# A change to a kernel

A Trainium2 kernel in Tile. Each change is traced through the code before it is run; then its result is given, and at the end why.

## The inputs

From the reference program:

~~~python
D_MODEL = 1024
BATCH = 1
SEQ = 256
DEPTH = 1
D_MIX = D_MODEL
N_GROUPS = 4
GROUP_W = D_MIX // N_GROUPS
A_HEADS = 4
A_QK_DIM = GROUP_W // A_HEADS // 2
A_V_DIM = 2 * A_QK_DIM
B_HEADS = 4
B_HEAD_DIM = GROUP_W // B_HEADS
MOBA_BLOCK = 256
MOBA_TOPK = 3
C_HEADS = 4
C_V_DIM = GROUP_W // C_HEADS
C_K_DIM = C_V_DIM // 2
GLA_RANK = 16
GLA_TAU = 16.0
GLA_CHUNK = 64
D_WIDTH = GROUP_W
D_BLOCKS = 4
D_BLOCK_DIM = D_WIDTH // D_BLOCKS
CONV_W = 4
LRU_C = 8.0
N_EXPERTS = 32
TOP_K = 4
D_FF = D_MODEL
SWIGLU_ALPHA = 1.702
SWIGLU_LIMIT = 7.0
MOE_BLOCK = 128
Q_BLOCK = 128
EPS = 1e-6
A_Q = A_HEADS * 2 * A_QK_DIM
A_K = A_HEADS * 2 * A_QK_DIM
A_V = A_HEADS * A_V_DIM
B_Q = GROUP_W
B_K = GROUP_W
B_V = GROUP_W
C_Q = C_HEADS * C_K_DIM
C_K = C_HEADS * C_K_DIM
C_V = C_HEADS * C_V_DIM
C_G = GLA_RANK
C_R = C_HEADS * C_V_DIM
D_X = D_WIDTH
D_G = D_WIDTH
D_IN = A_Q + A_K + A_V + B_Q + B_K + B_V + C_Q + C_K + C_V + C_G + C_R + D_X + D_G
DEPTH_2 = 2
SSD_EXPAND = 2
def setup_inputs(seed=0):
    out = dict(first_inputs(seed))
    for name, value in second_inputs(seed + 1).items():
        if name != "x":
            out[name + "_2"] = value
    return out
def setup_inputs(seed=0):
    import zlib
    import numpy as np
    out = dict(_drawn_inputs(seed))
    spreads = {}
    factors = {'a_q_gain': 4.051,
     'a_k_gain': 4.673,
     'a_lam_k1': 3.68,
     'a_lam_q2': 200.0,
     'a_out_gain': 3.04,
     'b_q_gain': 8.0,
     'b_k_gain': 8.0,
     'c_b_g': 3.78,
     'c_out_gain': 4.027,
     'd_conv_b': 2.675,
     'd_b_a': 30.257,
     'd_b_x': 8.0,
     'router_b': 2.974,
     'exp_b_up': 8.0,
     'exp_b_down': 8.0,
     'ffn1_post_g_2': 3.593,
     'mix_post_g_2': 2.726,
     'ssd_d_2': 4.616,
     'ssd_norm_g_2': 3.051,
     's5_lambda_re_2': 64.0,
     's5_lambda_im_2': 24.496,
     's5_b_re_2': 34.368,
     's5_b_im_2': 35.064,
     's5_c_re_2': 34.488,
     's5_c_im_2': 34.488,
     's5_log_step_2': 25.68,
     'ffn2_pre_g_2': 4.119,
     'ffn2_post_g_2': 16.505}
    for name, (base, spread) in spreads.items():
        noise = np.random.default_rng([zlib.crc32(name.encode()), seed]).standard_normal(out[name].shape)
        drawn = base * np.exp(spread * noise) if base else spread * noise
        out[name] = __import__('jax').numpy.asarray(drawn.astype(out[name].dtype))
    for name, factor in factors.items():
        out[name] = (out[name] * factor).astype(out[name].dtype)
    return out
~~~

## The kernel

This version passes the check below. Parts that the changes do not touch are left out, as marked.

~~~python
import math
from contextlib import ExitStack, contextmanager
import numpy as np
import concourse.bacc as bacc
import concourse.bass as bass
import concourse.tile as tile
from concourse import mybir
from concourse.bass_utils import run_bass_kernel_spmd
F32 = mybir.dt.float32
F32R = mybir.dt.float32r
I32 = mybir.dt.int32
AF = mybir.ActivationFunctionType
ALU = mybir.AluOpType
P = 128
T = 256
KD = 8
EPS = 1e-6
def dram_ap(t, offset, dims):
    return bass.AP(tensor=t.tensor, offset=t.offset + offset, ap=[list(d) for d in dims])
# ... lines 20 to 23 left out
        self.tiles = tiles
# ... lines 25 to 33 left out
        self.count, self.table = 0, None
# ... lines 35 to 56 left out
    def written(self, a, by=None):
# ... lines 58 to 64 left out
    def mark(self, a, end, by=None):
# ... lines 66 to 95 left out
class Engine:
    def __init__(self, engine, cost, clocks):
        self.engine, self.cost, self.clocks, self.clock = engine, cost, clocks, 0.0
    def __getattr__(self, name):
        f, c = getattr(self.engine, name), self.clocks
        def call(out, *args, **kw):
# ... lines 102 to 116 left out
            c.count += 1
# ... lines 118 to 123 left out
class Thread:
    def __init__(self, gen, ready, lab, small):
        self.gen, self.wait, self.done, self.ready, self.lab, self.small = gen, 0, False, ready, lab, small
    def step(self):
        if self.done:
            return
        try:
            r = next(self.gen)
            self.wait = r or 0
        except StopIteration:
            self.done = True
class Core:
    EARLY, SOON, MORE, POOL, ACT, PLAIN, LEAN = 0.7, 0.0, 2.0, 2.0, 1.0, -2.0, 0.5
# ... lines 137 to 143 stand in the diff
    pages, hold = None, False
    lab = "k"
    def __init__(self, nc, tc, ctx, ins, outs, off):
        nc = Clocks(nc)
        self.nc, self.tc, self.a, self.o, self.voff = nc, tc, ins, outs, off
        pool = lambda name, **k: ctx.enter_context(tc.tile_pool(name=name, bufs=1, **k))
        self.sb, self.ps_pool = pool("sb"), pool("ps", space=bass.MemoryType.PSUM)
# ... lines 151 to 153 left out
        self.srcs, self.keys, self.order = [], [], []
        self.raws, self.halves, self.uses, self.rings = {}, {}, {}, {}
        self.room = dict(raw=self.NRAW, ps=8)
        self.du = self.sh = self.sl = self.uh = 0
# ... lines 158 to 163 left out
    def phase(self, raws, halves, n4, n2, n1, end):
        self.end, self.last = end, sum(u < end for u in self.order)
        self.NRAWX = self.room["rawx"] = raws
        self.room.update(p4=n4, p2=n2, ps=8)
        self.NHALF, self.NP4, self.NP2, self.NP1 = halves, n4, n2, n1
        with self.tc.tile_pool(name=f"pages{n4}", bufs=1) as self.pages:
            yield
        self.pages = None
    def t(self, shape, tag, bufs=1, dt=F32):
        self.n += 1
        pool = self.sb if tag in self.KEEP or self.pages is None else self.mid if tag in self.MID else self.pages
        tile = pool.tile(list(shape), dt, name=f"{self.lab}_{tag}_{self.n}", tag=tag, bufs=bufs)
        self.nc.reuse(tile, self.rings.setdefault((id(pool), tag), []), bufs)
        return tile
    def p4(self, shape, dt=F32):
        return self.t(shape, "p4", self.NP4, dt)
    def p2(self, shape, dt=F32):
        return self.t(shape, "p2", self.NP2, dt)
    def p1(self, shape=(P, T), dt=F32):
        return self.t(shape, "p1", self.NP1, dt)
    def fm(self, n=2, dt=F32):
        return FM([self.p4([P, 4, T], dt) for _ in range(n)])
    def psum(self):
        self.n += 1
        tile = self.ps_pool.tile([P, 512], F32, name=f"{self.lab}_ps_{self.n}", tag="ps", bufs=8)
        self.nc.reuse(tile, self.rings.setdefault("ps", []), 8)
        return tile
    def scratch(self, shape, tag):
        self.n += 1
        return self.dr.tile(list(shape), F32, name=f"{tag}_{self.n}", tag=f"{tag}_{self.n}")
    def vec(self, name):
        off, n = self.voff[name]
        return self.vecs[:, off:off + n]
    def consts(self):
        nc = self.nc
        q = nc.gpsimd
        self.ident = self.t([P, P], "ident")
        q.memset(self.ident, 1.0)
        q.affine_select(self.ident, self.ident, pattern=[[1, P]], base=0, channel_multiplier=-1, compare_op=ALU.is_equal, fill=0.0)
        self.causal = self.t([P, P], "causal")
        q.memset(self.causal, 1.0)
        q.affine_select(self.causal, self.causal, pattern=[[1, P]], base=0, channel_multiplier=-1, compare_op=ALU.is_ge, fill=0.0)
        for name, val, shape in (("ones_d", 1.0 / 1024.0, [P, P]), ("ones_g", 1.0 / 512.0, [P, P]), ("eps", EPS, [P, 1]), ("one", 1.0, [P, 1]),
                                 ("one32", 1.0, [32, P])):
            t = self.t(shape, name)
# ... lines 209 to 216 stand in the diff
        for key, src, *use in items:
            self.keys.append(key)
            self.srcs.append(src)
            if use:
                self.uses[len(self.keys) - 1] = use[0]
            else:
                self.order.append(len(self.keys) - 1)
    def load(self):
        while self.du < len(self.srcs) and not self.hold:
            own = self.room["rawx"] and self.du < self.end
            if not own and not self.room["raw"]:
                break
            tag = "rawx" if own else "raw"
            self.room[tag] -= 1
            raw = self.t([P, 2048], tag, self.NRAWX if own else self.NRAW)
            self.nc.sync.dma_start(raw, self.srcs[self.du])
            self.raws[self.du] = raw, tag
            self.du += 1
    def load_to(self, unit):
        self.load()
        while self.du <= unit:
# ... lines 238 to 247 left out
    def use_up(self, unit):
        while self.uses and min(self.uses) <= unit:
# ... lines 250 to 254 left out
    def half_tag(self):
        own = self.sh < 2 * self.last and self.sh % self.NHALF >= 4
        return ("x", self.NHALF - 4, self.pages) if own else ("", 4, self.sb)
# ... lines 258 to 285 left out
    def split_high(self):
        u, i = self.order[self.sh // 2], self.sh % 2
        self.load_to(u)
        x, n, _ = self.half_tag()
# ... lines 290 to 305 left out
    def half(self, key, held=1):
# ... lines 307 to 312 left out
    def spawn(self, gen, wait=0, small=False):
        c = self.nc
        th = Thread(gen, c.end if self.stepping else c.tensor.clock, self.lab, small)
        th.wait = wait
        self.threads.insert(sum(t.small for t in self.threads) if small else len(self.threads), th)
        return th
# ... lines 319 to 331 left out
        lab, now, self.later = self.lab, self.later, []
# ... lines 333 to 339 left out
        self.lab = lab
# ... lines 341 to 345 left out
        c, lab = self.nc, self.lab
        n, c.end, self.stepping, self.lab = c.count, 0.0, True, th.lab
        th.step()
        th.lab, self.lab, self.stepping = self.lab, lab, False
# ... lines 350 to 354 left out
    def tick(self, budget):
        if self.static:
            self.due()
            for th in list(self.threads):
                th.wait -= th.wait > 0
                while not th.done and not th.wait:
# ... lines 361 to 391 left out
    def finish(self, *ths):
        self.rounds(lambda: all(th.done for th in ths), ths)
# ... lines 394 to 398 left out
    def need(self, **n):
        lab = self.lab
        while not self.has(n):
            yield 1
        self.take(n)
        self.lab = lab
# ... lines 405 to 408 left out
    def give(self, **n):
        for k, m in n.items():
            self.room[k] += m
# ... lines 412 to 418 left out
        self.nc.scalar.activation(r, ps, AF.Abs_reciprocal_sqrt, bias=self.eps)
# ... lines 420 to 423 left out
        v.scalar_tensor_tensor(t, ps, EPS, r, op0=ALU.add, op1=ALU.mult)
# ... lines 425 to 428 left out
    def either(self, n, *ins):
        ready = max([self.nc.written(a) for a in ins], default=0.0)
        return self.v if max(self.v.clock, ready) + n * 0.00104 <= max(self.q.clock, ready) + n * 0.00215 else self.q
# ... lines 432 to 444 left out
        self.grab(p2=1)
# ... lines 446 to 450 left out
        self.grab(ps=1)
        return self.psum()
    def mean(self, sqs, ones):
        ps = self.psum()[:, :T]
# ... lines 455 to 457 left out
    def unit_mm(self, key, x, ps, ms=(0, 1)):
# ... lines 459 to 465 left out
class Block2(Core):
# ... lines 467 to 482 left out
    def mixer_units(self, l):
        wi = self.a["win2"]
# ... lines 485 to 498 left out
        ps = self.psum()
        for _ in range(2 * n):
# ... lines 501 to 504 left out
        self.lab = "bnd"
# ... lines 506 to 528 left out
        self.grab(p4=4)
# ... lines 530 to 557 left out
        self.grab(ps=1)
# ... lines 559 to 570 left out
        self.lab = "close"
        banks, sqs = fin
        sqs.append(self.square1(banks[3][:, T:]))
        self.grab(ps=1, p2=4)
# ... lines 575 to 587 left out
    def ffn(self, l, x, banks, gpost, gpre):
        nc, v = self.nc, self.v
        lead, xu, rstd = self.boundary(x, banks, gpost, gpre, "gu")
        self.lab = "ffn"
# ... lines 592 to 627 left out
        acc += [self.bank() for _ in range(4)]
        for i in range(1, 11):
            for j in (2 * i, 2 * i + 1):
                ps = up(j)
                ths.append(self.defer(lambda j=j, ps=ps: act(j, ps)))
            down(i - 1)
        self.give(p4=4)
        self.finish(*ths)
        self.warm_rsqrt(acts[21][0].bitcast(F32))
        ws = [self.half(("dn", 10), i + 1) for i in range(2)]
# ... lines 638 to 644 left out
    def cmul(self, orr, oi, ar, ai, br, bi, t1, t2, v=None):
        v = v or self.either(t1.free_size() * 6)
        v.tensor_mul(t1, ar, br)
        v.tensor_mul(t2, ai, bi)
        yield
        v.tensor_sub(orr, t1, t2)
        v.tensor_mul(t1, ar, bi)
        yield
# ... lines 653 to 665 stand in the diff
        q.dma_start(lr, a["s5_lr"][l])
# ... lines 667 to 687 stand in the diff
        v.tensor_scalar(kk, ph, 1.0 / (2 * math.pi), 12582912.0, op0=ALU.mult, op1=ALU.add)
        v.tensor_scalar_add(kk, kk, -12582912.0)
        c1 = 6.28125
# ... lines 691 to 695 left out
        v.tensor_scalar(ph, ph, pi, -pi, op0=ALU.min, op1=ALU.max)
        th, ex, em, rho = (sm() for _ in range(4))
        yield 1
# ... lines 699 to 704 stand in the diff
        self.lab = "s5b"
        v.tensor_mul(s2, s2, s2)
        v.tensor_scalar(cs, s2, -2.0, 1.0, op0=ALU.mult, op1=ALU.add)
# ... lines 708 to 715 left out
        v.tensor_scalar_add(rho, em, 1.0)
        x1, x2 = kk, n2
        pr, pim = [sm() for _ in range(4)], [sm() for _ in range(4)]
# ... lines 719 to 725 stand in the diff
        v.tensor_mul(den, lr, lr)
        v.tensor_mul(x1, li, li)
        v.tensor_add(den, den, x1)
# ... lines 729 to 845 stand in the diff
            for g in range(2):
                rows = slice(g * 64, g * 64 + 64)
                for ri in range(2):
                    nc.sync.dma_start(LT[ri][rows], dram_ap(ld, ((ri * 2 + g) * 4 * NP + hf * H) * 64, [[NP * 64, 4], [0, 16], [1, H * 64]]))
                    nc.sync.dma_start(BT[ri][rows], dram_ap(a["s5_bt"], (((l * 2 + ri) * 2 + g) * 16 * NP + hf * H) * 64,
                                                            [[0, 4], [NP * 64, 16], [1, H * 64]]))
                for j in range(4):
                    r0 = g * 64 + j * 16
                    nc.sync.dma_start(tp[r0:r0 + 16], dram_ap(kd, hf * H * 32 * 112 + g * 16 * 112 + (3 - j) * 16,
                                                              [[112, 16], [32 * 112, H], [1, 64]]))
# ... lines 856 to 871 stand in the diff
        v, q = self.v, self.q
        while "win" not in s5:
            yield 1
        E, win = s5["E"], s5["win"]
        u2, z = [], []
        self.lab = "s5i"
        for hf in range(2):
            u = self.p4([P, H, 64])
            for g in range(2):
                for j in range(4):
                    r0 = g * 64 + j * 16
                    nc.sync.dma_start(u[r0:r0 + 16], dram_ap(ud, (hf * 512 + g * 16) * T + j * 64, [[T, 16], [32 * T, H], [1, 64]]))
            u2.append(u)
        yield 3
        z = win
        def mm_in(b):
            hf, b4 = divmod(b, 4)
            ps = self.psum().rearrange("p (r a c) -> p r a c", r=2, a=4)
            for i in range(4):
                p = b4 * 4 + i
                for ri in range(2):
                    for g in range(2):
                        rows = slice(g * 64, g * 64 + 64)
                        nc.tensor.matmul(ps[rows, ri, i], win[hf][ri][rows, p], u2[hf][rows, p], start=True, stop=True,
                                         skip_group_check=True)
            return ps
        self.lab = "s5i"
        yield from self.need(ps=1)
        nxt, late = mm_in(0), None
        yield 1
        for b in range(8):
            self.lab = "s5i"
            hf, b4 = divmod(b, 4)
# ... lines 905 to 910 left out
            pp = slice(b4 * 4, b4 * 4 + 4)
            er, ei = E[hf][0][:, pp], E[hf][1][:, pp]
            tmp = self.p2([P, 2, 4, 64])
            t1, t2 = tmp[:, 0], tmp[:, 1]
# ... lines 915 to 929 left out
            if b4 % 2 == 1:
                yield from self.need(p2=1)
                self.lab = "s5i"
                pp = slice(b4 * 4 - 4, b4 * 4 + 4)
# ... lines 934 to 946 left out
                er, ei = E[hf][0][:, pp, c], E[hf][1][:, pp, c]
# ... lines 948 to 960 left out
        self.give(p2=2, p4=4)
        yd = self.scratch([1024, T], "yd")
        for hf in range(2):
            self.lab = "s5o"
            y5 = u2[hf]
            for b in range(2):
# ... lines 967 to 969 left out
                for i in range(8):
                    p = b * 8 + i
                    for step in range(3):
                        for g in range(2):
                            rows = slice(g * 64, g * 64 + 64)
# ... lines 975 to 993 left out
        self.lab = "s5o"
        yf = self.fm()
        for hf in range(2):
            nc.sync.dma_start(yf.tiles[hf], yd[hf * 512:hf * 512 + 512].rearrange("(k p) t -> p k t", p=P))
        yield 3
        self.lab = "s5o"
        res.update(y=(self.fm(dt=F32R), self.fm(dt=F32R)))
# ... lines 1001 to 1004 left out
        self.give(p4=2)
    def ssd_steps(self, l, dps, r, res):
        nc, a, v = self.nc, self.a, self.v
        self.lab = "dt"
# ... lines 1009 to 1012 left out
        self.give(ps=1)
# ... lines 1014 to 1036 left out
        yield from self.need(ps=1)
        self.lab = "dt"
# ... lines 1039 to 1048 left out
        self.give(ps=1)
# ... lines 1050 to 1055 left out
        res.update(tok=tok, dd=dd, acd=acd)
    def ssd_group(self, l, g, xg, zg, res, ybr, there):
# ... lines 1058 to 1061 left out
        yield from self.need(p4=4 + self.SPARE, ps=3)
        self.give(p4=self.SPARE)
        self.lab = "ssd"
# ... lines 1065 to 1084 left out
        self.lab = "ssd"
# ... lines 1086 to 1089 left out
        X = self.p4([P, 2, 8, 64])
# ... lines 1091 to 1096 left out
        self.give(ps=1)
# ... lines 1098 to 1100 left out
        yield from self.need(p2=2, ps=1)
        self.lab = "ssd"
# ... lines 1103 to 1127 left out
        self.lab = "ssd"
        st = self.p2([P, 8, 64])
        nc.scalar.copy(st, sps.rearrange("p (h q) -> p h q", h=8))
        self.give(ps=1)
        yield 1
        self.lab = "ssd"
# ... lines 1134 to 1156 left out
        self.give(p4=5, p2=2)
        yield 1
        yield from self.need(p2=2)
        self.lab = "ssd"
# ... lines 1161 to 1164 left out
        self.lab = "ssd"
        self.give(p2=1)
        yield from self.need(ps=1)
        ms = self.mean([sq], self.ones_g)
        self.give(p2=1)
        yield 1
        self.lab = "ssd"
        r = self.rstd(ms)
        self.give(ps=1)
# ... lines 1174 to 1180 left out
        yield from self.need(p4=2)
        self.lab = "ssd"
# ... lines 1183 to 1186 left out
        self.give(p4=1)
# ... lines 1188 to 1192 left out
        self.lab = "u5"
# ... lines 1194 to 1248 left out
        self.give(p4=4)
# ... lines 1250 to 1310 left out
        self.give(p4=4)
# ... lines 1312 to 1335 left out
        self.give(p4=4)
# ... lines 1337 to 1346 left out
        self.give(p4=4)
        self.finish(*groups)
        self.give(p4=1)
        self.grab(p4=4)
# ... lines 1351 to 1373 left out
        self.give(p4=12)
# ... lines 1375 to 1396 left out
        self.give(p4=4)
# ... lines 1398 to 1401 left out
        s5, build = first or self.s5_start(0)
# ... lines 1403 to 1413 left out
        s5 = {}
# ... lines 1415 to 1419 left out
class Kernel(Block2):
# ... lines 1421 to 1430 left out
    PA, PB, PC = 0, 3, 2
# ... lines 1432 to 1435 left out
        win = [((n, 0), a["win1"][i]) for n, i in self.WIN]
# ... lines 1437 to 1447 left out
    WIN = [("cqk", 6), ("cv", 7), ("cr", 8), ("aq", 0), ("ak", 1), ("av", 2), ("dx", 9), ("dg", 10), ("bq", 3), ("bk", 4), ("bv", 5)]
# ... lines 1449 to 1469 left out
        v.tensor_reduce(self.four, f3, axis=mybir.AxisListType.X, op=ALU.add)
# ... lines 1471 to 1495 left out
        lab, self.lab = self.lab, "ada"
# ... lines 1497 to 1511 left out
        self.lab = lab
# ... lines 1513 to 1534 left out
        lab = self.lab
# ... lines 1536 to 1541 left out
        yield from self.need(ps=2)
# ... lines 1543 to 1550 left out
        self.lab = lab
        rs = []
        for ps in pss:
# ... lines 1554 to 1557 left out
        for x, ps, r, gain, out in zip(xs, pss, rs, gains, outs):
# ... lines 1559 to 1566 left out
        lab = self.lab
        yield
        self.lab = lab
# ... lines 1570 to 1610 left out
        lab = self.lab
        yield from self.need(ps=3)
        self.lab = lab
# ... lines 1614 to 1626 left out
        self.lab = lab
        res = []
        for pr in range(2):
# ... lines 1630 to 1640 left out
        lab = self.lab
        o, sq = self.p2([P, 2, T]), self.p2([P, 2, T])
        for i, ps in enumerate(pss):
# ... lines 1644 to 1646 left out
        self.lab = lab
# ... lines 1648 to 1651 left out
        self.lab = lab
# ... lines 1653 to 1656 left out
        self.give(ps=3)
# ... lines 1658 to 1669 left out
        self.lab = "aa"
# ... lines 1671 to 1674 left out
        self.lab = "aa"
# ... lines 1676 to 1716 left out
        self.lab = "aa"
        yield from self.out_norm(oa, og, [(y[0][i], y[1][i]) for i in range(2)])
    def attn_b(self, qk, vb, y):
        nc, v = self.nc, self.v
        self.lab = "ab"
        qn, kn = self.p2([P, 2, T]), self.p2([P, 2, T])
        yield from self.headnorm(qk, (self.vec("bqg"), self.vec("bkg")), self.blk64, (qn, kn))
        self.lab = "ab"
        wb, mx, sc = {}, {}, 64 ** -0.5
        yield from self.need(ps=4)
        self.lab = "ab"
        ps = {j: self.scores(qn, kn, 4, 64, j) for j in (1, 0)}
# ... lines 1729 to 1743 left out
        self.lab = "ab"
        ob = yield from self.attn_av(wb, vb)
        for pr in range(2):
# ... lines 1747 to 1750 left out
        self.give(ps=3)
    def gla(self, qk, vc, gl, wg2, rg, y):
        nc, v, q = self.nc, self.v, self.q
        yield from self.need(ps=1)
        self.lab = "gla"
# ... lines 1756 to 1760 left out
        self.give(ps=1)
        yield from self.log1pexp(gy, ge, gu, gw_)
        self.lab = "gla"
        v.scalar_tensor_tensor(gy, gy, 0.0, gw_, op0=ALU.min, op1=ALU.subtract)
        v.tensor_scalar_mul(gy, gy, 1.0 / 16.0)
        seg, bc = self.p1(), self.p1()
        q.memset(seg, 1.0)
        q.memset(seg.rearrange("p (c t) -> p c t", c=4)[:, :, 0:1], 0.0)
        v.tensor_tensor_scan(bc, seg, gy, 0.0, op0=ALU.mult, op1=ALU.add)
# ... lines 1770 to 1773 left out
        eb, kd = self.p1(), self.p1()
# ... lines 1775 to 1781 left out
        self.lab = "gla"
# ... lines 1783 to 1839 left out
        yield from self.need(ps=2)
        self.lab = "gla"
        kps = self.psum()
# ... lines 1843 to 1857 left out
        self.lab = "gla"
# ... lines 1859 to 1861 left out
        self.give(ps=2)
# ... lines 1863 to 1865 left out
        yield from self.need(ps=3)
        self.lab = "gla"
        res = []
        for pr in range(2):
            ps = self.psum()[:, :T]
            for hh in range(2):
# ... lines 1872 to 1877 left out
                for c in range(1, 4):
                    nc.tensor.matmul(o[:, c * 64:c * 64 + 64], st[rows, c - 1], qin[rows, c * 64:c * 64 + 64], start=False, stop=c == 3,
                                     skip_group_check=True, tile_position=(hd * 32, hh * 64))
            res.append(ps)
        yield 1
        self.lab = "gla"
        yield from self.out_norm(res, self.vec("cog"), [(y[0][4 + i], y[1][4 + i]) for i in range(2)], rg[0])
    def lru(self, dx, dg, y):
        nc, v, q = self.nc, self.v, self.q
        self.lab = "lru"
# ... lines 1888 to 1902 left out
        self.lab = "lru"
        v.tensor_copy(sc_[:, 0:2], lam)
        yield from self.log1pexp(sc_[:, 0:2], sc_[:, 2:4], sc_[:, 4:6], sc_[:, 6:8])
        self.lab = "lru"
        v.scalar_tensor_tensor(sc_[:, 0:2], sc_[:, 0:2], 0.0, sc_[:, 6:8], op0=ALU.min, op1=ALU.subtract)
        v.tensor_scalar_mul(sc_[:, 0:2], sc_[:, 0:2], 4.0)
        yield from self.need(ps=2)
        self.lab = "lru"
        gates = []
        for m in range(2):
            ps = self.psum()
            for w in range(2):
                for b in range(2):
                    rows = slice(b * 64, b * 64 + 64)
# ... lines 1917 to 1920 left out
        for m in range(2):
            L, ig = self.p1(), self.p1()
# ... lines 1923 to 1925 left out
        self.give(ps=2)
        yield 1
        e2s = []
        for m in range(2):
            self.lab = "lru"
            L, ig = st[m]
# ... lines 1932 to 1972 left out
        self.lab = "mix"
# ... lines 1974 to 2019 left out
        def to_sb(name, ps, func=AF.Copy, scale=1.0):
# ... lines 2021 to 2036 left out
        for j, (n, _) in enumerate(self.WIN):
# ... lines 2038 to 2112 left out
    def route(self, lps, meanwhile):
        nc, v = self.nc, self.nc.vector
        NE, NP = self.NE, self.NE // 2
        self.lab = "route"
# ... lines 2117 to 2120 left out
        one = self.t([P, NE], "one_e")
# ... lines 2122 to 2151 left out
        self.lab = "route"
# ... lines 2153 to 2160 left out
        cnt, key, pos, side, irow, junk = (row(f"ro{i}") for i in range(6))
# ... lines 2162 to 2165 left out
        v.tensor_reduce(pos, cmp, axis=mybir.AxisListType.X, op=ALU.add)
        v.tensor_scalar(side, pos, NP - 0.5, None, op0=ALU.is_gt)
        v.tensor_scalar(junk, pos, -1.0, NE - 1.0, op0=ALU.mult, op1=ALU.add)
        v.tensor_tensor(irow, pos, junk, op=ALU.min)
        v.scalar_tensor_tensor(pos, irow, 2.0, side, op0=ALU.mult, op1=ALU.add)
        cols = self.t([P, 2], "qcol")
        v.scalar_tensor_tensor(junk, pos, 1.0, self.four, op0=ALU.mult, op1=ALU.mult, accum_out=cols[:, 0:1])
        v.scalar_tensor_tensor(junk, cnt, 1.0, self.four, op0=ALU.mult, op1=ALU.mult, accum_out=cols[:, 1:2])
# ... lines 2174 to 2223 left out
    def route_rest(self):
        v = self.v
        NE, NP = self.NE, self.NE // 2
        caps = self.caps
        over, m8 = self.t([P, NP, 2], "over"), self.t([P, 8], "om8")
# ... lines 2229 to 2237 left out
        self.rd = self.scratch([P, 2, 2, NE], "rd")
        self.rgd = self.scratch([P, 2, NE], "rgd")
        self.nc.gpsimd.dma_start(self.rd, ro)
        self.nc.gpsimd.dma_start(self.rgd, self.sgate.rearrange("p t s i -> p t (s i)"))
    def moe_bias(self, raw):
        nc = self.nc
        self.lab = "ebias"
        hl = self.p4([P, 1024], F32R)
        nc.scalar.copy(hl, raw)
        for r in (32, 96):
            self.q.tensor_sub(hl[r:r + 32], raw[r:r + 32], hl[r:r + 32].bitcast(F32))
        self.bias = hl
    def moe(self, x, ms):
        nc, a = self.nc, self.a
        v = self.v
        NE, NP = self.NE, self.NE // 2
        mm = nc.tensor.matmul
        SP, PE = [mybir.EngineType.SP], [mybir.EngineType.PE]
        self.lab = "moe"
        self.static, self.hold = True, True
        for n in self.MIX:
            delattr(self, n)
        stages = [("up", 0, 0)]
        for p in range(NP):
            stages.append(("up", p, 1))
            if p + 1 < NP:
                stages.append(("up", p + 1, 0))
            stages.append(("down", p, 0))
# ... lines 2266 to 2286 left out
        raw, bd = self.p4([P, 1024]), self.p4([96, 1024])
# ... lines 2288 to 2313 left out
        def prep(p):
# ... lines 2315 to 2325 left out
            tmp = self.p1([P, P])
# ... lines 2327 to 2349 left out
        def gemm(label, p, bank, x, first):
# ... lines 2351 to 2353 left out
            for k in range(KD):
                j = done[0]
                w, c = places[j], k % 2 * 1024
                for g in range(2):
                    cc = slice(c + g * 512, c + g * 512 + 512)
                    for i in range(4):
                        rows = slice(i * 32, i * 32 + 32)
                        m = w[:, i // 3, cc] if i else w[:, bass.ds(s["src"], 1), cc].rearrange("p o c -> p (o c)")
                        mm(bank[g][rows], x(k)[:, rows], m, start=first and k == 0, stop=k == KD - 1, skip_group_check=True,
                           tile_position=(0, i * 32))
# ... lines 2364 to 2400 left out
        def scatter(p, bank):
# ... lines 2402 to 2407 left out
            for m in range(KD):
                self.lab = "scat"
                mm(acc[m // 2][:, (m % 2) * T:(m % 2 + 1) * T], y[:, m * P:(m + 1) * P], s["pT"], start=False, stop=p == NP - 1,
                   skip_group_check=True)
# ... lines 2412 to 2414 left out
        def down(p):
            self.lab = "down"
            bank = [self.psum() for _ in range(2)]
            s = S[p]
            gemm("down", p, bank, lambda k: s["at", k // 4][:, k % 4], True)
            th = self.spawn(scatter(p, bank))
            th.step()
            return th
        def lower_bias():
            self.lab = "moe"
            g3, gT, b3, ps = self.p1([P, 2, 96]), self.p1([96, T], F32R), self.p4([96, 1024], F32R), self.psum()
            v.tensor_copy(g3.rearrange("p t (r e) -> p t r e", r=3), self.gate[:, :, None, :].to_broadcast([P, 2, 3, NE]))
# ... lines 2427 to 2430 left out
            for t in range(2):
                nc.tensor.transpose(ps[:96, t * P:(t + 1) * P], g3[:, t], self.ident)
# ... lines 2433 to 2435 left out
            v.tensor_sub(gT[64:], ps[64:96, :T], gT[64:].bitcast(F32))
            yield 1
            self.lab = "moe"
# ... lines 2439 to 2444 stand in the diff
        self.budget = None
        up(0, 0)
        lb = self.spawn(lower_bias())
        for p in range(NP):
            last = p + 1 == NP
            if not last:
                pr = self.spawn(prep(p + 1), self.PB)
            ac = up(p, 1)
# ... lines 2453 to 2464 stand in the diff
        if self.uh // 2 < len(self.order):
            while self.sh < self.uh + 3:
                self.split_high()
            for _ in range(2):
                self.split_low(self.q)
        self.finish(sc)
        self.busy_pe(self.DM3)
        g2 = self.mod[:, 40:48]
        self.static = False
        for k in range(KD):
            v.scalar_tensor_tensor(x[:, k], acc[k // 2][:, (k % 2) * T:(k % 2 + 1) * T], g2[:, k:k + 1], x[:, k], op0=ALU.mult, op1=ALU.add)
        if self.sl < self.sh:
            self.split_low(v)
        big = nc.values_load(self.left, min_val=0, max_val=T)
        with self.tc.If(big > 0):
            self.overflow(x, hT, g2)
        self.hold = False
    def overflow(self, x, hT, g2):
        nc, a = self.nc, self.a
        v = nc.vector
        mm = nc.tensor.matmul
        for blk in range(2):
            with self.tc.For_i(0, 32, 1) as e:
                ex = nc.values_load(self.eorder[0:1, bass.ds(e, 1)], engines=[mybir.EngineType.SP], min_val=0, max_val=31,
                                    skip_runtime_bounds_check_because="a place in a permutation of 32")
                one = lambda t, *ix: t[(bass.ds(ex, 1),) + ix]
# ... lines 2491 to 2497 left out
                for t in range(2):
                    nc.tensor.transpose(ps[:, t * P:(t + 1) * P], pm[:, t], self.ident)
                for t in range(2):
                    mm(ps[:, T:T + 1], pm[:, t], rg[:, 1, t:t + 1], start=t == 0, stop=t == 1, skip_group_check=True)
# ... lines 2502 to 2506 left out
                for b in range(2):
                    ps = self.psum()
                    for k in range(4):
                        kk = b * 4 + k
                        for t in range(2):
                            mm(ps[:, k * P:(k + 1) * P], hT[t][:, kk * P:(kk + 1) * P], pm[:, t], start=t == 0, stop=t == 1,
                               skip_group_check=True)
# ... lines 2514 to 2518 left out
                def gemm(wname, ix, lhs, bank):
                    for u in range(4):
                        for i in range(2):
                            raw = self.p4([P, 1024])
# ... lines 2523 to 2552 left out
def host_block2(d):
    f = lambda n: np.asarray(d[n + "_2"])
    c = np.ascontiguousarray
    out, vecs, off = {}, [], {}
# ... lines 2557 to 2563 left out
    L = 2
# ... lines 2565 to 2596 left out
def host_block1(d, vecs, off):
# ... lines 2598 to 2616 left out
    def rows(w):
        return w.reshape(8, P, 256).transpose(1, 0, 2).reshape(P, 2048)
    cqk = np.concatenate([p["cq"], p["ck"]], 1)
    out["win1"] = c(np.stack([pair(p["aq"]), pair(p["ak"]), rows(p["av"]), pair(p["bq"]), pair(p["bk"]), rows(p["bv"]),
                              pair(cqk), rows(p["cv"]), pair(p["cr"]), pair(p["dx"]), pair(p["dg"])]))
# ... lines 2622 to 2639 left out
def emit(nc, tc, ctx, ins, outs, off, mode="full"):
    k = Kernel(nc, tc, ctx, ins, outs, off)
    ctx.enter_context(tc.manual_schedule())
    x = k.t([P, KD, T], "h")
    nc.sync.dma_start(x, ins["x"])
    if mode in ("full", "mix1", "b1"):
        k.enqueue(k.block1_units())
        n1 = len(k.keys)
    if mode in ("full", "l1", "b2"):
        k.enqueue(k.block2_units(1 if mode == "l1" else 2))
    if mode in ("full", "mix1", "b1"):
        with k.block("first"):
            with k.phase(2, 4, 13, 15, 30, n1):
                k.ada_load()
# ... lines 2654 to 2657 left out
            if mode != "mix1":
                with k.phase(0, 4, k.NP42, k.NP22, k.NP12, n1):
                    k.moe(x, ms)
    if mode in ("full", "l1", "b2"):
        if mode != "full":
            k.consts()
        with k.block("second"), k.phase(0, 4, 26, 7, 12, len(k.keys)):
# ... lines 2665 to 2668 left out
def build(arrays, off):
    nc = bacc.Bacc("TRN2", target_bir_lowering=False, num_devices=1)
    ins = {n: nc.dram_tensor(n, v.shape, mybir.dt.from_np(v.dtype), kind="ExternalInput").ap() for n, v in arrays.items()}
    out = nc.dram_tensor("out", (P, KD, T), F32, kind="ExternalOutput").ap()
    with tile.TileContext(nc) as tc, ExitStack() as ctx:
        emit(nc, tc, ctx, ins, dict(out=out), off)
    return nc
def kernel(**d):
    arrays, vecs, off = host_block2(d)
    arrays.update(host_block1(d, vecs, off))
# ... lines 2679 to 2683 left out
~~~

## The check

Each version is built for the chip and then run in the instruction-level simulator with its race detector on. The run must end, and the outputs must be finite and agree with the reference within bounds. A version can fail by a data race, a semaphore race, a deadlock, NaN or inf, wrong values, a read of memory that it has not written, or a refusal by the build. The simulator fills memory that was never written with NaN and refuses most reads of bytes that still belong to an earlier tile. Tile gives a tile its slot at its first write; tiles of one tag take their slots in the order in which the code first writes them, while other ready work may be reordered; a deadlock over slots is found when the kernel is built.

## Change 1, to the kernel above

~~~diff
--- before.py
+++ after.py
@@ -137,7 +137,7 @@
     static = False
     FINE, LATE = 2, 1.0
     stepping = False
-    KEEP = ("raw", "whi", "wlo", "ident", "causal", "ones_d", "ones_g", "eps", "one", "one32", "junk", "ident64", "vecs")
+    KEEP = ("raw", "whi", "wlo", "ident", "causal", "ones_d", "ones_g", "eps", "one", "one32", "junk", "id16", "s5_r4", "vecs")
     MID = ("iota", "four", "group", "upper", "ones", "mod", "adaA", "rw", "rb")
     NRAW = 3
     LENT = ()
@@ -209,8 +209,8 @@
             nc.vector.memset(t, val)
             setattr(self, name, t)
         self.junk = self.t([P, 1], "junk")
-        self.ident64 = self.t([P, 64], "ident64")
-        nc.vector.tensor_add(self.ident64, self.ident[:, :64], self.ident[:, 64:])
+        self.id16 = self.t([P, 16], "id16")
+        nc.vector.tensor_reduce(self.id16, self.ident.rearrange("p (a e) -> p e a", e=16), axis=mybir.AxisListType.X, op=ALU.add)
         self.vecs = self.t(self.a["vecs"].shape, "vecs")
         q.dma_start(self.vecs, self.a["vecs"])
     def enqueue(self, items):
@@ -653,13 +653,16 @@
         v.tensor_mul(t2, ai, br)
         v.tensor_add(oi, t1, t2)
         yield
-    def s5_build(self, l, res):
+    def s5_pre(self, l):
         nc, a = self.nc, self.a
         NP, H = 32, 16
         q, v = self.q, self.v
+        count = iter(range(99))
+        t4 = lambda shape: self.t(shape, ("whi", "wlo")[next(count) % 2], 4)
+        t8 = lambda shape: self.t(shape, "raw", self.NRAW)
+        cmul = lambda *p: self.cmul(*p, v=v)
         self.lab = "s5b"
-        yield from self.need(p4=3)
-        small = self.p4([P, 32, NP])
+        small = t4([P, 32, NP])
         free = iter(range(32))
         sm = lambda: small[:, next(free)]
         lr, li, stp, al, ph, kk, sn, s2, cs, nn, n2 = (sm() for _ in range(11))
@@ -667,21 +670,21 @@
         q.dma_start(li, a["s5_li"][l])
         for g in range(2):
             q.dma_start(stp[g * 64:(g + 1) * 64], dram_ap(a["s5_ls"], l * 64 + g, [[0, 64], [2, NP]]))
-        G0 = self.p4([P, 2, NP, 16])
+        G0 = t4([P, 2, NP, 16])
         q.dma_start(G0[:, 0], a["s5_cr"][l])
         q.dma_start(G0[:, 1], a["s5_ci"][l])
-        Bn = self.p4([P, 2, NP, 16])
+        Bn = t4([P, 2, NP, 16])
         q.dma_start(Bn[:, 0], a["s5_br"][l])
         q.dma_start(Bn[:, 1], a["s5_bi"][l])
-        dsk = self.t([P, NP], "s5_dsk")
-        for g in range(2):
-            q.dma_start(dsk[g * 64:g * 64 + 64], dram_ap(a["s5_d"], (l * 2 + g) * 16 * NP, [[0, 4], [NP, 16], [1, NP]]))
-        yield 4
+        dsk = self.t([P, 8], "s5_dsk")
+        for b in range(4):
+            q.dma_start(dsk[b * 32:b * 32 + 32], dram_ap(a["s5_d"], l * 1024 + b, [[NP, 32], [4, 8], [1, 1]]).rearrange("p a o -> p (a o)"))
+        yield 8
         self.lab = "s5b"
         v.tensor_scalar_mul(G0[:, 1], G0[:, 1], -1.0)
         v.tensor_scalar_min(lr, lr, -1e-4)
         nc.scalar.activation(stp, stp, AF.Exp)
-        yield 1
+        yield 2
         self.lab = "s5b"
         v.tensor_mul(al, lr, stp)
         v.tensor_mul(ph, li, stp)
@@ -699,6 +702,7 @@
         nc.scalar.activation(ex, al, AF.Exp)
         yield 2
         nc.scalar.activation(th, al, AF.Tanh, scale=0.5)
+        yield 2
         nc.scalar.activation(sn, ph, AF.Sin)
         nc.scalar.activation(s2, ph, AF.Sin, scale=0.5)
         yield 2
@@ -719,7 +723,7 @@
         v.tensor_mul(pr[0], rho, cs)
         v.tensor_mul(pim[0], rho, sn)
         for k, (x, y) in ((1, (0, 0)), (2, (1, 0)), (3, (1, 1))):
-            yield from self.cmul(pr[k], pim[k], pr[x], pim[x], pr[y], pim[y], x1, x2)
+            yield from cmul(pr[k], pim[k], pr[x], pim[x], pr[y], pim[y], x1, x2)
         nr, den = al, nn
         v.tensor_mul(nr, em, cs)
         v.scalar_tensor_tensor(nr, s2, -2.0, nr, op0=ALU.mult, op1=ALU.add)
@@ -729,117 +733,131 @@
         yield
         v.reciprocal(den, den)
         v.tensor_scalar_mul(li, li, -1.0)
-        L = self.t([P, 2, 4, NP], "s5_L")
+        self.lab = "s5b"
+        L = t4([P, 2, 4, NP])
         qr, qi = L[:, 0, 3], L[:, 1, 3]
-        yield from self.cmul(qr, qi, nr, pim[0], lr, li, x1, x2)
+        yield from cmul(qr, qi, nr, pim[0], lr, li, x1, x2)
         v.tensor_mul(qr, qr, den)
         v.tensor_mul(qi, qi, den)
         for j in range(3):
-            yield from self.cmul(L[:, 0, j], L[:, 1, j], pr[2 - j], pim[2 - j], qr, qi, x1, x2)
+            yield from cmul(L[:, 0, j], L[:, 1, j], pr[2 - j], pim[2 - j], qr, qi, x1, x2)
+        yield 2
         self.lab = "s5b"
         ld = self.scratch([2, 2, 4, NP, 64], "ld")
-        yield 2
-        yield from self.need(ps=1, p4=4)
-        self.lab = "s5b"
         lps = self.psum()
-        lt = self.p1([P, 2, P])
+        lt = t4([P, 2, P])
         for ri in range(2):
             nc.tensor.transpose(lps[:, ri * P:(ri + 1) * P], L[:, ri].rearrange("p j n -> p (j n)"), self.ident)
-        G = [(self.p4([P, H, 4, 16]), self.p4([P, H, 4, 16])) for _ in range(2)]
-        for hf in range(2):
-            pp = slice(hf * H, hf * H + H)
-            cr, nci = G0[:, 0, pp], G0[:, 1, pp]
-            for k in range(4):
-                yield from self.need(p2=1)
-                self.lab = "s5b"
-                tmp = self.p2([P, 2, H, 16])
-                t1, t2 = tmp[:, 0], tmp[:, 1]
-                br = pr[k][:, pp, None].to_broadcast([P, H, 16])
-                bi = pim[k][:, pp, None].to_broadcast([P, H, 16])
-                e = self.either(6 * H * 16)
-                e.tensor_mul(t1, cr, br)
-                e.tensor_mul(t2, nci, bi)
-                e.tensor_add(G[hf][0][:, :, k], t1, t2)
-                e.tensor_mul(t1, nci, br)
-                e.tensor_mul(t2, cr, bi)
-                e.tensor_sub(G[hf][1][:, :, k], t1, t2)
-                self.give(p2=1)
-                yield
         yield 1
         self.lab = "s5b"
         v.tensor_copy(lt, lps[:, :T].rearrange("p (r c) -> p r c", r=2))
-        self.give(ps=1)
         for ri in range(2):
-            nc.sync.dma_start(dram_ap(ld, ri * 2 * 4 * NP * 64, [[64, P], [4 * NP * 64, 2], [1, 64]]), lt[:, ri].rearrange("p (g n) -> p g n", g=2))
-        yield from self.need(p4=3)
-        BB = self.p4([P, NP, 32]), self.p4([P, NP, 32])
+            q.dma_start(dram_ap(ld, ri * 2 * 4 * NP * 64, [[64, P], [4 * NP * 64, 2], [1, 64]]), lt[:, ri].rearrange("p (g n) -> p g n", g=2))
+        BB = t4([P, NP, 32]), t4([P, NP, 32])
         for b in BB:
-            v.memset(b, 0.0)
-        yield
+            q.memset(b, 0.0)
+        yield 2
         for g in range(2):
+            self.lab = "s5b"
             rows = slice(g * 64, g * 64 + 64)
             bc = lambda x: x[rows, :, None].to_broadcast([64, NP, 16])
             dst = [b[rows, :, g * 16:g * 16 + 16] for b in BB]
-            tmp = self.p4([P, 2, NP, 16])
-            yield from self.cmul(dst[0], dst[1], Bn[rows, 0], Bn[rows, 1], bc(qr), bc(qi), tmp[rows, 0], tmp[rows, 1])
-        self.give(p4=2)
+            tmp = t4([P, 2, NP, 16])
+            yield from cmul(dst[0], dst[1], Bn[rows, 0], Bn[rows, 1], bc(qr), bc(qi), tmp[rows, 0], tmp[rows, 1])
+        gd = self.scratch([2, P, 2048], "gd")
+        kt = t4([P, 8, 112])
+        q.memset(kt[:, :, 0:48], 0.0)
+        for hf in range(2):
+            self.lab = "s5b"
+            G = t8([P, 2, H, 4, 16])
+            pp = slice(hf * H, hf * H + H)
+            cr, nci = G0[:, 0, pp], G0[:, 1, pp]
+            tmp = t4([P, 2, 2, H, 16])
+            for k in range(4):
+                self.lab = "s5b"
+                t1, t2 = tmp[:, k % 2, 0], tmp[:, k % 2, 1]
+                br = pr[k][:, pp, None].to_broadcast([P, H, 16])
+                bi = pim[k][:, pp, None].to_broadcast([P, H, 16])
+                v.tensor_mul(t1, cr, br)
+                v.tensor_mul(t2, nci, bi)
+                yield
+                v.tensor_add(G[:, 0, :, k], t1, t2)
+                v.tensor_mul(t1, nci, br)
+                yield
+                v.tensor_mul(t2, cr, bi)
+                v.tensor_sub(G[:, 1, :, k], t1, t2)
+                yield
+            yield 1
+            self.lab = "s5b"
+            q.dma_start(gd[hf], G.rearrange("p r h k c -> p (r h k c)"))
+            kps = self.psum()[:, :T].rearrange("p (a c) -> p a c", c=64)
+            for i in range(H):
+                p = hf * H + i
+                o = kps[32 * (p % 4):32 * (p % 4) + 32, i // 4]
+                for ri in range(2):
+                    nc.tensor.matmul(o[:, 0:16], BB[ri][:, p], G0[:, ri, p], start=ri == 0, stop=ri == 1, skip_group_check=True,
+                                     tile_position=(0, 32 * (p % 4)))
+                for ri in range(2):
+                    nc.tensor.matmul(o[:, 16:64], BB[ri][:, p], G[:, ri, i, 0:3].rearrange("p k c -> p (k c)"),
+                                     start=ri == 0, stop=ri == 1, skip_group_check=True, tile_position=(0, 32 * (p % 4)))
+            yield 1
+            v.tensor_copy(kt[:, hf * 4:hf * 4 + 4, 48:112], kps)
         self.lab = "s5b"
+        tmp = t4([P, 8, 16])
+        v.tensor_tensor(tmp, self.id16[:, None, :].to_broadcast([P, 8, 16]), dsk[:, :, None].to_broadcast([P, 8, 16]), op=ALU.mult)
+        v.tensor_add(kt[:, :, 48:64], kt[:, :, 48:64], tmp)
+        kd = self.scratch([8, P, 112], "kd")
+        q.dma_start(kd.rearrange("a p c -> p a c"), kt)
         r4 = self.t([P, NP], "s5_r4", 2)
         v.tensor_mul(r4, rho, rho)
         v.tensor_mul(r4, r4, r4)
         ur, ui, wr, wi = cs, sn, ph, ex
         for _ in range(2):
-            yield from self.cmul(wr, wi, ur, ui, ur, ui, x1, x2)
+            yield from cmul(wr, wi, ur, ui, ur, ui, x1, x2)
             ur, ui, wr, wi = wr, wi, ur, ui
-        yield from self.need(p4=5)
         self.lab = "s5b"
-        E = [(self.p4([P, H, 64]), self.p4([P, H, 64])) for _ in range(2)]
-        for er, ei in E:
-            v.memset(er[:, :, 0:1], 1.0)
-            v.memset(ei[:, :, 0:1], 0.0)
+        ed = self.scratch([2, P, 2048], "ed")
+        E = [t8([P, 2, H, 64]) for _ in range(2)]
+        for e in E:
+            v.memset(e[:, 0, :, 0:1], 1.0)
+            v.memset(e[:, 1, :, 0:1], 0.0)
         m = 1
         while m < 64:
             for hf in range(2):
-                er, ei = E[hf]
+                self.lab = "s5b"
+                er, ei = E[hf][:, 0], E[hf][:, 1]
                 bc = lambda x: x[:, hf * H:hf * H + H, None].to_broadcast([P, H, m])
-                tmp = self.p4([P, 1024])
+                tmp = t4([P, 1024])
                 t1, t2 = (tmp[:, i * 512:i * 512 + H * m].rearrange("p (a b) -> p a b", b=m) for i in range(2))
-                yield from self.cmul(er[:, :, m:2 * m], ei[:, :, m:2 * m], er[:, :, :m], ei[:, :, :m], bc(ur), bc(ui), t1, t2)
+                yield from cmul(er[:, :, m:2 * m], ei[:, :, m:2 * m], er[:, :, :m], ei[:, :, :m], bc(ur), bc(ui), t1, t2)
             m *= 2
             if m < 64:
-                yield from self.cmul(wr, wi, ur, ui, ur, ui, x1, x2)
+                yield from cmul(wr, wi, ur, ui, ur, ui, x1, x2)
                 ur, ui, wr, wi = wr, wi, ur, ui
-        self.give(p4=2)
-        yield from self.need(ps=1)
         self.lab = "s5b"
-        kps = self.psum().rearrange("p (a c) -> p a c", c=64)
-        for p in range(NP):
-            o = kps[32 * (p % 4):32 * (p % 4) + 32, p // 4]
-            hf, ph_ = divmod(p, H)
+        for hf in range(2):
+            q.dma_start(ed[hf], E[hf].rearrange("p r h m -> p (r h m)"))
+        self.s5_made[l] = dict(ld=ld, gd=gd, kd=kd, ed=ed, r4=r4)
+    def s5_build(self, l, res):
+        nc, a = self.nc, self.a
+        NP, H = 32, 16
+        made = self.s5_made[l]
+        ld, kd = made["ld"], made["kd"]
+        self.lab = "s5b"
+        yield from self.need(p4=8)
+        self.lab = "s5b"
+        G = [[self.p4([P, H, 4, 16]) for _ in range(2)] for _ in range(2)]
+        E = [[self.p4([P, H, 64]) for _ in range(2)] for _ in range(2)]
+        for hf in range(2):
             for ri in range(2):
-                nc.tensor.matmul(o[:, 0:16], BB[ri][:, p], G0[:, ri, p], start=ri == 0, stop=ri == 1, skip_group_check=True,
-                                 tile_position=(0, 32 * (p % 4)))
-            for ri in range(2):
-                nc.tensor.matmul(o[:, 16:64], BB[ri][:, p], G[hf][ri][:, ph_, 0:3].rearrange("p k c -> p (k c)"),
-                                 start=ri == 0, stop=ri == 1, skip_group_check=True, tile_position=(0, 32 * (p % 4)))
-            if p % 4 == 3:
-                yield 1 if p == NP - 1 or p % 16 == 15 else 0
-                self.lab = "s5b"
-        self.give(p4=3)
-        yield from self.need(p4=1)
-        kt = self.p4([P, 8, 112])
-        v.memset(kt[:, :, 0:48], 0.0)
-        v.tensor_copy(kt[:, :, 48:112], kps)
-        self.give(ps=1)
-        kd = self.scratch([8, P, 112], "kd")
-        nc.sync.dma_start(kd.rearrange("a p c -> p a c"), kt)
-        self.give(p4=1)
+                half = slice(ri * 1024, ri * 1024 + 1024)
+                nc.sync.dma_start(E[hf][ri].rearrange("p h m -> p (h m)"), made["ed"][hf, :, half])
+                nc.sync.dma_start(G[hf][ri].rearrange("p h k c -> p (h k c)"), made["gd"][hf, :, half])
         toep, win = [], []
-        yield 4
         for hf in range(2):
+            yield 1
+            yield from self.need(p4=8)
             self.lab = "s5b"
-            pp = slice(hf * H, hf * H + H)
-            yield from self.need(p4=8)
             tp = self.p4([P, H, 64])
             LT = self.p4([P, H, 64]), self.p4([P, H, 64])
             BT = self.p4([P, H, 64]), self.p4([P, H, 64])
@@ -856,16 +874,12 @@
             yield 3
             self.lab = "s5b"
             wr, wi, tmp = (self.p4([P, H, 64]) for _ in range(3))
-            e = self.either(2 * H * 64, tp)
-            e.tensor_mul(tmp, self.ident64[:, None, :].to_broadcast([P, H, 64]), dsk[:, pp, None].to_broadcast([P, H, 64]))
-            e.tensor_add(tp, tp, tmp)
-            w = wr, wi
             for _ in self.cmul(wr, wi, LT[0], LT[1], BT[0], BT[1], wi, tmp):
                 yield
             self.give(p4=3 if hf else 5)
             toep.append(tp)
-            win.append(w)
-        res.update(win=win, toep=toep, G=G, E=E, r4=r4)
+            win.append((wr, wi))
+        res.update(win=win, toep=toep, G=G, E=E, r4=made["r4"])
     def s5_run(self, s5, ud, res):
         nc = self.nc
         H = 16
@@ -2439,6 +2453,11 @@
             acc.extend(self.psum() for _ in range(4))
             for m in range(KD):
                 mm(acc[m // 2][:, (m % 2) * T:(m % 2 + 1) * T], b3[:, m * P:(m + 1) * P], gT, start=m % 2 == 0, stop=False, skip_group_check=True)
+        def matrices():
+            self.s5_made = {}
+            for l in range(2):
+                for r in self.s5_pre(l):
+                    yield max(r or 0, 1)
         acc = []
         for _ in prep(0):
             pass
@@ -2453,12 +2472,14 @@
             if not p:
                 self.finish(lb)
                 self.route_rest()
+                s5 = self.spawn(matrices())
             if not last:
                 self.finish(pr)
                 up(p + 1, 0)
             self.finish(ac)
             self.settle()
             sc = down(p)
+        self.finish(s5)
         self.hold = False
         self.load()
         self.hold = True
~~~

### Trace

1. The hunks in order.
 - `KEEP`: `ident64` goes out, `id16` and `s5_r4` come in (pool `sb`).
 - `consts`: `id16` [P,16] from a `tensor_reduce` over `ident`.
 - `s5_build` becomes `s5_pre`: `small`, `G0`, `Bn`, `L`, `lt`, `BB`, `kt` and the temporaries move to tags `whi`/`wlo` (4 slots each, alternating), and `G`, `E` to `raw` (`NRAW = 3`). `dsk` shrinks to [P,8], and the added yields only space the work.
 - The G, K and E parts are reordered. The skip term D moves from `tp` into `kt`. DRAM scratch `gd`, `ed` is new, `kd` and `ld` stay, and results go to `self.s5_made[l]`.
 - The new `s5_build` reloads G and E into p4 tiles.
 - `moe`: generator `matrices()`, spawned at p = 0 after `route_rest`, finished before the late `self.load()`.

2. `id16` values. `self.ident.rearrange("p (a e) -> p e a", e=16)` gives [128,16,8], and the reduction over X sums a. Element [r,e] is the sum of ident[r, 16a+e], which is 1 exactly when r % 16 == e. r = 0 gives e = 0, r = 37 gives e = 5, r = 127 gives e = 15. The write covers all 16 columns and follows the `ident` writes through Tile's dependency. The output has X removed, shape [P,16]: legal.

3. Does `dsk` hold the right D? The old read was `(l*2+g)*16*NP` + c·NP + p. The new one is l·1024 + b + r·NP + 4a for partition 32b + r. With r = 16g + c this is (2l+g)·512 + c·32 + (4a+b), so p = 4a + b. Entry (partition 32(p%4)+16g+c, column p//4) is D[p,g,c]. For b = 3, r = 31, a = 7 the offset is 1023: in bounds. The four DMAs fill all 128 rows. `rearrange("p a o -> p (a o)")` merges step 4 count 8 with step 1 count 1; the unit dimension carries no stride, so the addresses are unchanged. Whether the helper accepts that merge is not printed.

4. Does moving D to `kt` give the same Toeplitz matrix? `tp` row g·64+j·16+c reads `kd` columns (3−j)·16 .. +64. Its column 16i+e is kt column 48 + 16(i−j) + e. The old term was nonzero at i = j, e = c, which is kt column 48 + c. The new add writes columns 48:64 with id16[r,e]·dsk. At j = 3 the read starts at 0 and column 48+e is its last block; at j = 0 it starts at 48. Both agree.

5. The K matmuls. i = 0: partitions 0..31, column block 0. i = 7 in half 1: p = 23, partitions 96..127, block 1, copied to kt block 5 = 23//4. i = 15: block 3. The copy of 4 blocks per half to columns 48:112 and the memset of 0:48 cover `kt`. PSUM flags: the pair for 0:16 closes before the start for 16:64 in that quadrant clears its bits, so a cleared bit meets no open group. The Trainium skill's PSUM page says `first_mm` clears bits and not data, so the finished 16 columns stay.

6. Do the `whi`/`wlo` slots run out inside `s5_pre`? Creation order alternates. `whi`: small, Bn, lt, BB1, tmp(g=1), tmp(hf=0), the D product. `wlo`: G0, L, BB0, tmp(g=0), kt, tmp(hf=1). At BB1 `whi` holds small, Bn, lt, BB1: four. tmp(g=1) needs one; `lt` is released once its two DMAs to `ld` end, and nothing later feeds them. Slots come from a free pool, so `small` living to the end does no harm. At `kt`, `wlo` holds G0, L, BB0, tmp(g=0); the last is done after the g = 0 cmul. At tmp(hf=1): G0, BB0, kt and one. The E temporaries are short lived. Widths: small 1024 floats, kt 896, tmp 1024; `raw` 2048 for G (2·16·64) and E. All equal or below the tags' use.

7. `raw` slots: G0, G1, E0, E1 over three. E1 needs the first G back, released after `gd[0]` and the half's matmuls, all earlier in code. For l = 1 the same holds.

8. Could `raw`, `whi` or `wlo` still be held by weight units when `matrices` runs? Units loaded but unsplit would be freed only by `split_high`/`split_low` after `self.finish(s5)`; then G's write would block `v`, the `gd` DMA would block `q`, and `split_low(self.q)` could not run. `self.hold = True` stops loads during `moe`, and the late `self.load()` followed by splits up to `uh + 3` fits slots that are empty there. How many units the mixer fetched ahead lies in left-out lines, so this stays open without a printed fault.

9. PSUM slots: `psum()` takes one of eight without room accounting, as static `moe` code does. `acc` holds four, and up and down banks two each. `lps` and `kps` are held from a PE write to one `v` copy emitted one yield later. The copies depend only on earlier PE work, so a late bank waits on them without a printed cycle.

10. Values that live on. pr, pim feed G and are not touched by the squarings, which use cs, sn, ph, ex. qr, qi sit in `L` and are last read in the BB cmul. `rho` is intact for `r4`. E: column 0 is set, then m = 1..32 doubles to 64; at m = 32, t1 and t2 take 512 columns each of 1024. Every element is written before the `ed` DMA.

11. Reload. `gd[hf]` is written as (r h k c), 2048 columns; the half `ri*1024` is r. `ed` likewise is (r h m). Each p4 tile gets its 1024 columns. These DRAM tiles are Tile-tracked, so the sync reads wait for the gpsimd writes; the Trainium skill's DMA page says a queue alone would not order them. `ld` and `kd` keep their old layouts.

12. Room for p4. `need(p4=8)` covers G and E, then 8 per half with gives of 5 and 3: 8, 16, 11, 19, 16. The old path also held G and E as 8 before this loop, so the end state of 16 is the same, and 19 is below 26. The remaining body of `s5_build` uses neither `v`, `q` nor `dsk`. `r4` is in `sb` with two slots, one per l, so it survives the phase change. `self.s5_made` is set on the first step of `matrices`, which `finish(s5)` completes.

13. Forecast. The index moves, the lifetimes and the cross-phase DRAM handover agree. The riskiest new access is G and E in the lent `raw` slots; `self.finish(s5)` before `self.hold = False` and `self.load()` orders it against later units, with prefetched ones the residual risk (a deadlock). A pass is expected.

Verdict before the run: it passes the check (chance of passing: 69 in 100).

### Result

The version deadlocked.

~~~text
DeadlockException: Deadlock detected!
Tile s5b_raw_581_3397 (needed by I-3410, InstTensorTensor from kernel.py::118) is waiting for a slot of tag 'raw' of pool 'sb' (bufs=3); all of that tag's slots are held by ada_raw_349_1840, wo1_raw_348_1831, wo1_raw_357_1902.
Tile down_place_593_3505 (needed by I-3506, InstDMACopy from kernel.py::118) is waiting for a slot of tag 'place' of pool 'pages9' (bufs=4); all of that tag's slots are held by down_place_590_3476, up_place_578_3391, up_place_583_3420, up_place_584_3443.
If the tiles on a line above must be live at the same time, raise bufs= for their tag or give some of them another tag.
  line 2701, in kernel: nc = build(arrays, off)
  line 2694, in build: with tile.TileContext(nc) as tc, ExitStack() as ctx:
~~~

## Trying a fix

Step 8 found this: `s5b_raw_581_3397` is the first `G`, I-3410 its first `tensor_add`, and `ada_raw_349_1840`, `wo1_raw_348_1831` and `wo1_raw_357_1902` are the prefetched units. `E` repeats the slip. Both need slots free during `moe`; `whi` and `wlo` suffice in 1024-column halves.

~~~diff
--- before.py
+++ after.py
@@ -660,5 +660,4 @@
         count = iter(range(99))
         t4 = lambda shape: self.t(shape, ("whi", "wlo")[next(count) % 2], 4)
-        t8 = lambda shape: self.t(shape, "raw", self.NRAW)
         cmul = lambda *p: self.cmul(*p, v=v)
         self.lab = "s5b"
@@ -768,10 +767,10 @@
         kt = t4([P, 8, 112])
         q.memset(kt[:, :, 0:48], 0.0)
+        tmp = t4([P, 2, 2, H, 16])
         for hf in range(2):
             self.lab = "s5b"
-            G = t8([P, 2, H, 4, 16])
+            G = t4([P, H, 4, 16]), t4([P, H, 4, 16])
             pp = slice(hf * H, hf * H + H)
             cr, nci = G0[:, 0, pp], G0[:, 1, pp]
-            tmp = t4([P, 2, 2, H, 16])
             for k in range(4):
                 self.lab = "s5b"
@@ -782,13 +781,14 @@
                 v.tensor_mul(t2, nci, bi)
                 yield
-                v.tensor_add(G[:, 0, :, k], t1, t2)
+                v.tensor_add(G[0][:, :, k], t1, t2)
                 v.tensor_mul(t1, nci, br)
                 yield
                 v.tensor_mul(t2, cr, bi)
-                v.tensor_sub(G[:, 1, :, k], t1, t2)
+                v.tensor_sub(G[1][:, :, k], t1, t2)
                 yield
             yield 1
             self.lab = "s5b"
-            q.dma_start(gd[hf], G.rearrange("p r h k c -> p (r h k c)"))
+            for ri in range(2):
+                q.dma_start(gd[hf, :, ri * 1024:ri * 1024 + 1024], G[ri].rearrange("p h k c -> p (h k c)"))
             kps = self.psum()[:, :T].rearrange("p (a c) -> p a c", c=64)
             for i in range(H):
@@ -799,5 +799,5 @@
                                      tile_position=(0, 32 * (p % 4)))
                 for ri in range(2):
-                    nc.tensor.matmul(o[:, 16:64], BB[ri][:, p], G[:, ri, i, 0:3].rearrange("p k c -> p (k c)"),
+                    nc.tensor.matmul(o[:, 16:64], BB[ri][:, p], G[ri][:, i, 0:3].rearrange("p k c -> p (k c)"),
                                      start=ri == 0, stop=ri == 1, skip_group_check=True, tile_position=(0, 32 * (p % 4)))
             yield 1
@@ -818,13 +818,13 @@
         self.lab = "s5b"
         ed = self.scratch([2, P, 2048], "ed")
-        E = [t8([P, 2, H, 64]) for _ in range(2)]
-        for e in E:
-            v.memset(e[:, 0, :, 0:1], 1.0)
-            v.memset(e[:, 1, :, 0:1], 0.0)
+        E = [(t4([P, H, 64]), t4([P, H, 64])) for _ in range(2)]
+        for er, ei in E:
+            v.memset(er[:, :, 0:1], 1.0)
+            v.memset(ei[:, :, 0:1], 0.0)
         m = 1
         while m < 64:
             for hf in range(2):
                 self.lab = "s5b"
-                er, ei = E[hf][:, 0], E[hf][:, 1]
+                er, ei = E[hf]
                 bc = lambda x: x[:, hf * H:hf * H + H, None].to_broadcast([P, H, m])
                 tmp = t4([P, 1024])
@@ -837,5 +837,6 @@
         self.lab = "s5b"
         for hf in range(2):
-            q.dma_start(ed[hf], E[hf].rearrange("p r h m -> p (r h m)"))
+            for ri in range(2):
+                q.dma_start(ed[hf, :, ri * 1024:ri * 1024 + 1024], E[hf][ri].rearrange("p h m -> p (h m)"))
         self.s5_made[l] = dict(ld=ld, gd=gd, kd=kd, ed=ed, r4=r4)
     def s5_build(self, l, res):
~~~

No `raw` slot is asked for any more. During G, `whi` holds `small`, `BB[1]`, the shared `tmp` and `G[1]`; `wlo` holds `G0`, `BB[0]`, `kt` and `G[0]`: four each, with no spare. During E, three and two stay live beside the temporaries. Earlier code frees every reused slot, and no tile grows. The main remaining risk is the unaccounted PSUM bank for `kps`, which the deadlock may have hidden; a pass is still likelier. Chance of passing: 77 in 100.

The patched version passed the check.

The patched version passed, so the G and E halves fit `whi` and `wlo` during `moe`, and the feared deadlock over the bank of `kps` did not occur; it was not run on a chip. How many `whi` and `wlo` slots already split halves still held on entry to `moe` lies in left-out lines, so that the two tags suffice rested on the run and not on the printed code. The patch cures the fault: nothing in `s5_pre` asks for a `raw` slot. It gives up separate storage for the two halves of G: the second now waits for the reads of the first.

## Why change 1 failed

The deciding rule is that a first write waits for a slot, so a slot never comes free when its release cannot run until the write that needs it has run.

`emit` enqueues `block2_units` before the first block runs. `load` goes on while `self.du < len(self.srcs) and not self.hold`, and once `self.du` reaches `self.end` it takes `raw`. `self.static, self.hold = True, True` comes too late: the tile numbers 348 to 357, against 581 for `G`, show that the slots were taken earlier. The labels `ada` and `wo1` name the code that ran at the load and not the unit; that the units are those of the second block is inferred, since the first block's last splits lie in left-out lines. The splits printed in `moe` are emitted after `self.finish(s5)`, and their low halves run on `q` and `v`, behind the `gd` DMA and the blocked write of `G`. The full `place` tag is likely a consequence of the blocked vector queue.

Before the change the same read-ahead was harmless, because nothing printed in `moe` took a `raw` tile ahead of those splits.

On a chip. The build stops while the instructions are being ordered, so no program exists and nothing reaches a chip.

The trace in hindsight. Step 8 asked the right question and named the right mechanism, then left it "open without a printed fault". Its premise that the late load meets "slots that are empty there" was never checked, and step 7 counted three free `raw` slots on the same assumption.

The printed lines pointed the other way. `hold` starts False, and its first printed setting to True is inside `moe`. `load` has no bound at `n1`: past `self.end` it spends `self.room["raw"]`, and `split_high` calls it through `load_to`. As the first block's last units are split, freed `raw` slots can therefore go to second-block units. `self.hold = True` stops new loads but frees none already made.

Step 13 then called this "residual risk" although nothing printed emptied the slots. The slot counts of step 6 for `whi` and `wlo` and the p4 sums of step 12 recount correctly. The pass of the patched version, which fills all four slots of both tags during G, bears out that `whi` and `wlo` were free for this work.

To carry over. When a change borrows a tag that a prefetcher also fills, find what the prefetcher has already loaded at the point of borrowing and where the code releases it. A flag that stops later loads does not empty the slots.
